# A change to a kernel

A Trainium2 kernel in Tile for eight cores. Each change is traced through the code before it is run; then its result is given, and at the end why.

## The inputs

From the reference program:

~~~python
D_MODEL = 1024
BATCH = 1
SEQ = 256
DEPTH = 2
DEC_BATCH = 1
DEC_SEQ = 2048
PAST_LEN = 256
GRID_W = 64
N_HEADS = 8
N_KV_HEADS = 2
HEAD_DIM = D_MODEL // 16
ATTN_W = N_HEADS * HEAD_DIM
KV_W = N_KV_HEADS * HEAD_DIM
CONV_W = D_MODEL // 4
POOL_W = D_MODEL // 4
POOL_WINDOWS = (2, 4, 8, 16)
POOL_GROUP = POOL_W // len(POOL_WINDOWS)
MIX_W = ATTN_W + CONV_W + POOL_W
SPLIT_SIZES = (ATTN_W, KV_W, KV_W, ATTN_W, CONV_W, CONV_W, CONV_W, CONV_W, POOL_W, POOL_W)
IN_W = sum(SPLIT_SIZES)
SPLIT_IDX = [int(i) for i in np.cumsum(SPLIT_SIZES)[:-1]]
CONV_K = 3
ROPE_THETA = 10000.0
Q_BLOCK = 128
EPS = 1e-6
kernel_name = "hybrid_dit_parallel_heads_step"
_drawn_inputs = setup_float32
def setup_float32(seed: int = 0) -> dict:
    key = jax.random.key(0)
    ks = jax.random.split(key, 20)
    f32 = jnp.float32
    nrm = lambda k, shape, s: jax.random.normal(k, shape, f32) * s
    return {
        "x_prompt": nrm(ks[0], (BATCH, SEQ, D_MODEL), 1.0),
        "x_sample": nrm(ks[1], (DEC_BATCH, DEC_SEQ, D_MODEL), 1.0),
        "cache_k": nrm(ks[2], (DEC_BATCH, DEPTH, PAST_LEN, N_KV_HEADS, HEAD_DIM), 1.0),
        "cache_v": nrm(ks[3], (DEC_BATCH, DEPTH, PAST_LEN, N_KV_HEADS, HEAD_DIM), 1.0),
        "c": nrm(ks[4], (DEC_BATCH, D_MODEL), 1.0),
        "c_ctx": nrm(ks[5], (D_MODEL,), 1.0),
        "norm_g": 1.0 + nrm(ks[6], (DEPTH, D_MODEL), 0.05),
        "w_ada": nrm(ks[7], (DEPTH, D_MODEL, 3 * D_MODEL), 0.5 * D_MODEL ** -0.5),
        "b_ada": nrm(ks[8], (DEPTH, 3 * D_MODEL), 0.02),
        "w_in": nrm(ks[9], (DEPTH, D_MODEL, IN_W), D_MODEL ** -0.5),
        "q_norm_g": 1.0 + nrm(ks[10], (DEPTH, HEAD_DIM), 0.05),
        "k_norm_g": 1.0 + nrm(ks[11], (DEPTH, HEAD_DIM), 0.05),
        "conv_w": nrm(ks[12], (DEPTH, CONV_K, CONV_W), CONV_K ** -0.5),
        "conv_b": nrm(ks[13], (DEPTH, CONV_W), 0.02),
        "pool_w": nrm(ks[14], (DEPTH, len(POOL_WINDOWS), POOL_GROUP, POOL_GROUP), POOL_GROUP ** -0.5),
        "pool_scale": 1.0 + nrm(ks[15], (DEPTH, POOL_W), 0.1),
        "w_out": nrm(ks[16], (DEPTH, MIX_W, D_MODEL), MIX_W ** -0.5),
        "final_g": 1.0 + nrm(ks[17], (D_MODEL,), 0.05),
    }
def setup_float32(seed=0):
    import zlib
    import numpy as np
    out = dict(_drawn_inputs(seed))
    spreads = {}
    factors = {'cache_k': 8.0, 'cache_v': 8.0, 'q_norm_g': 8.0, 'conv_b': 8.0, 'pool_scale': 4.511}
    for name, (base, spread) in spreads.items():
        noise = np.random.default_rng([zlib.crc32(name.encode()), seed]).standard_normal(out[name].shape)
        drawn = base * np.exp(spread * noise) if base else spread * noise
        out[name] = __import__('jax').numpy.asarray(drawn.astype(out[name].dtype))
    for name, factor in factors.items():
        out[name] = (out[name] * factor).astype(out[name].dtype)
    return out
def setup_inputs():
    return {k: jnp.asarray(v).astype(jnp.bfloat16) for k, v in setup_float32(0).items()}
~~~

## The kernel

This version passes the check below. Parts that the changes do not touch are left out, as marked.

~~~python
import numpy as np
import ml_dtypes
from concourse import mybir
import concourse.bass as bass
ACT = mybir.ActivationFunctionType
ALU = mybir.AluOpType
AX = mybir.AxisListType
BF = mybir.dt.bfloat16
F32 = mybir.dt.float32
NC = 8
TS, TP = 256, 32
T = TS + TP
SM, PR = slice(TP, T), slice(0, TP)
# ... lines 14 to 16 left out
GROUPS = [list(range(NC))]
# ... lines 18 to 34 left out
def _tables():
# ... lines 36 to 45 left out
    ic = np.zeros((NC, 128, 2, T), np.float32)
    for gi, win in enumerate((2, 4, 8, 16)):
        for nn, per, off in ((2048, TS, TP), (256, TP, 0)):
# ... lines 49 to 54 left out
    return cs, ic.reshape(NC * 128, 2 * T)
def kernel(tc, ins, outs):
# ... lines 57 to 62 left out
    def after(inst, dep, sync=False):
        kind = mybir.DependencyClass.Sync if sync else mybir.DependencyClass.NoSync
        tc.add_manual_dep(inst.ins, dep.ins.name, mybir.DependencyInfo(kind, mybir.DependencyReason.DATA),
                          reason="order")
    with (
# ... lines 68 to 70 left out
        tc.sbuf_pool(name="wk", bufs=2) as wk,
# ... lines 72 to 75 left out
    ):
        def psA(shape=(128, 2, 512), dt=F32):
            return pA.tile(list(shape), dt, name="psA", tag="A")
        def psM(shape=(128, 512), dt=F32):
            return pM.tile(list(shape), dt, name="psM", tag="M")
        def psV(shape=(128, 512), dt=F32):
            return pV.tile(list(shape), dt, name="psV", tag="V")
        def psP(shape=(128, 512), dt=F32):
            return pP.tile(list(shape), dt, name="psP", tag="P")
# ... lines 85 to 112 left out
        w_parts = {"kv": (512, 256), "q": (0, 512), "u": (2304, 256), "hc": (1280, 256), "cc": (1792, 256),
                   "za": (768, 512), "bc": (1536, 256), "zc": (2048, 256), "zp": (2560, 256)}
        w_place = {"u": ("wX", 0), "hc": ("wX", 256), "cc": ("wX", 512), "zp": ("wX", 768),
                   "za": ("wY", 0), "bc": ("wY", 512), "zc": ("wY", 768)}
        def load_w(l, W, big, names, gate=None):
            for nm in names:
# ... lines 119 to 129 left out
                if gate is not None:
                    after(d, gate, sync=True)
# ... lines 132 to 135 left out
        ps = psM((128, 512), BF)
# ... lines 137 to 142 left out
        nc.vector.tensor_scalar(ec[:], ec[:], 1.0, None, ALU.add)
# ... lines 144 to 148 left out
        nc.vector.tensor_tensor(csil[:, :, 1, :], s2v, csil[:, :, 0, :], ALU.subtract)
        cwh = pv[:, 22:42]
        def params():
            ps = psM((128, 512), BF)
# ... lines 153 to 157 left out
        def modulation(l, first=False):
            ps = psP()
# ... lines 160 to 164 left out
            if first:
# ... lines 166 to 168 left out
            nc.vector.tensor_tensor(ml[:], pj[:, :, 0, :],
                                    pv[:, 16 + 3 * l:19 + 3 * l].unsqueeze(2).to_broadcast([128, 3, 2]), ALU.add)
            last = nc.vector.tensor_tensor(ml[:], pj[:, :, 1, :], ml[:], ALU.add)
# ... lines 172 to 178 left out
            A = cst.tile([128, 8, 2], F32, name=f"A{l}")
            nc.vector.scalar_tensor_tensor(
                A[:], m24[:, 8:16, :], 1.0,
                pv[:, 8 * l:8 + 8 * l].unsqueeze(2).to_broadcast([128, 8, 2]), ALU.add, ALU.mult)
            return (A, m24[:, 0:8, :], m24[:, 16:24, :]), last
        m0, gate0 = modulation(0, first=True)
        mods = [m0]
        Ws, bigs = [{}, {}], [{}, {}]
        load_w(0, Ws[0], bigs[0], ["kv"])
        xT = cst.tile([128, 8, T], F32, name="xT")
        xps = []
        for hb in range(2):
            ps = psA((128, 4, 512), BF)
            for j in range(4):
                b = 4 * hb + j
                nc.tensor.transpose(ps[:, j, PR], xp[:, b * 128:(b + 1) * 128], ident[0:32, 0:32])
                for tb in range(2):
                    nc.tensor.transpose(ps[:, j, TP + tb * 128:TP + (tb + 1) * 128],
                                        xs[:, tb, b * 128:(b + 1) * 128], ident)
            nc.vector.tensor_copy(xT[:, 4 * hb:4 * hb + 4, :], ps[:, :, 0:T])
# ... lines 199 to 201 left out
        KP = [cst.tile([128, 8, TP], BF, name=f"KP_{l}") for l in range(2)]
        VP = [cst.tile([128, 8, TP], BF, name=f"VP_{l}") for l in range(2)]
        HG = [cst.tile([128, 10, 72], BF, name=f"HG_{l}") for l in range(2)]
        Q = [cst.tile([128, 4, TS], BF, name=f"Q{g}") for g in range(2)]
        QP = cst.tile([128, 4, TP], BF, name="QP")
        bdw = []
        def cache_loads(l, dep=None):
            kc = wk.tile([128, 2, 128], BF, name="kc")
# ... lines 210 to 215 left out
            for d in ds:
                if dep is not None:
                    after(d, dep, sync=True)
            return kc
        def cache_tiles(l, kc):
            ps = psP((128, 512), BF)
# ... lines 222 to 240 left out
        load_w(0, Ws[0], bigs[0], ["u", "hc", "cc", "za"], gate0)
        def score_limit():
            ps = psP((128, 4, 64))
# ... lines 244 to 248 left out
            nc.vector.tensor_scalar(lim[:], lim[:], 64.0, -SAFE, ALU.mult, ALU.add)
        lim = cst.tile([1, 2], F32, name="lim")
        def rstd(c0, c1, ps, sq_eng, src=None):
            n = c1 - c0
            for b in range(0, 8, 2):
                sq = wk.tile([128, 2, T], BF, name="sq")
                xv = xT[:, b:b + 2, c0:c1] if src is None else src[b // 4][:, b % 4:b % 4 + 2, c0:c1]
                if sq_eng is nc.scalar:
                    nc.scalar.activation(sq[:, :, 0:n], xv, ACT.Square)
                else:
                    sq_eng.tensor_tensor(sq[:, :, 0:n], xv, xv, ALU.mult)
                for j in range(2):
                    nc.tensor.matmul(ps[:, 0:n], lhsT=ones, rhs=sq[:, j, 0:n], start=(b + j == 0), stop=(b + j == 7))
            rs = wk.tile([128, T], F32, name="rs", bufs=1)
            nc.scalar.activation(rs[:, 0:n], ps[:, 0:n], ACT.Ln, scale=1.0 / 1024, bias=eps_t[:])
            nc.scalar.activation(rs[:, 0:n], rs[:, 0:n], ACT.Exp, scale=-0.5)
            return rs
        def silu(out, z, n):
            e = wk.tile([128, T], F32, name="esl")
# ... lines 268 to 271 left out
        CH = ((0, TP + 128), (TP + 128, T))
        class Layer:
            pass
        def make_layer(l):
            L = Layer()
            W = Ws[l]
            A, SH, GT = mods[l]
            st = {}
            def tiles():
                st["xn"] = lay.tile([128, 8, T], BF, name="xn")
                st["xlo"] = lay.tile([128, 8, TS], BF, name="xlo")
                st["mall"] = lay.tile([128, 2, 2, 4], BF, name="mall")
                st["VL"] = lay.tile([128, 2, 2, 65], BF, name="VL")
                st["KPl"] = lay.tile([128, 64], BF, name="KPl")
                nc.gpsimd.memset(st["VL"][:, :, :, 64:65], 1.0)
                st["KD"] = [[lay.tile([128, 128], BF, name=f"KD{g}{qb}") for g in range(2)] for qb in range(2)]
            def modulate(qb, rs, r0, xn_eng):
                xn = st["xn"]
                c0 = TP + qb * 128
                xm = wk.tile([128, 8, 128], F32, name="xm")
                for b in range(8):
                    nc.vector.scalar_tensor_tensor(xm[:, b], xT[:, b, c0:c0 + 128], A[:, b, 0:1],
                                                   rs[:, c0 - r0:c0 - r0 + 128], ALU.mult, ALU.mult)
                    if xn_eng is nc.scalar:
                        nc.scalar.activation(xn[:, b, c0:c0 + 128], xm[:, b], ACT.Identity, bias=SH[:, b, 0:1])
# ... lines 297 to 307 stand in the diff
                G.tensor_tensor(xq[:], xT[:, :, PR], rs[:, PR].unsqueeze(1).to_broadcast([128, 8, TP]), ALU.mult)
                G.tensor_tensor(xq[:], xq[:], A[:, :, 1:2].to_broadcast([128, 8, TP]), ALU.mult)
                G.tensor_tensor(st["xn"][:, :, PR], xq[:], SH[:, :, 1:2].to_broadcast([128, 8, TP]), ALU.add)
            def group_mm(out, lhs, rhs, first, start, stop):
                i = nc.tensor.matmul(out, lhsT=lhs, rhs=rhs, start=start, stop=stop, skip_group_check=True)
                if first is not None:
                    after(i, first)
                return i
            def headnorm(src, ss, n, gcol):
                sq = wk.tile([128, 512], BF, name="hsq")
                nc.scalar.activation(sq[:, 0:n], src, ACT.Square)
                nc.tensor.matmul(ss, lhsT=blk1, rhs=sq[:, 0:n], start=True, stop=True)
                hr = wk.tile([128, 512], F32, name="hr")
                nc.scalar.activation(hr[:, 0:n], ss, ACT.Ln, scale=1.0 / 64, bias=eps_t[:])
                nc.scalar.activation(hr[:, 0:n], hr[:, 0:n], ACT.Exp, scale=-0.5)
                st["last_hn"] = nc.vector.scalar_tensor_tensor(hr[:, 0:n], src, gcol, hr[:, 0:n], ALU.mult, ALU.mult)
                return hr
            def rope(hn, m, qb):
                n = m * 128
                cv = cs[:, 0:1, qb * 128:(qb + 1) * 128].to_broadcast([128, m, 128])
                sv = cs[:, 1:2, qb * 128:(qb + 1) * 128].to_broadcast([128, m, 128])
                sh = wk.tile([128, 4, 128], F32, name="sh", bufs=1)
                nc.vector.stream_shuffle(sh[:, 0:m, :].rearrange("p m t -> p (m t)"), hn[:, 0:n], SWAP)
                t1 = wk.tile([128, 4, 128], F32, name="t1")
                nc.gpsimd.tensor_tensor(t1[:, 0:m, :], hn[:, 0:n].rearrange("p (m t) -> p m t", m=m), cv, ALU.mult)
                nc.vector.tensor_tensor(sh[:, 0:m, :], sh[:, 0:m, :], sv, ALU.mult)
                nc.vector.tensor_tensor(t1[:, 0:m, :], t1[:, 0:m, :], sh[:, 0:m, :], ALU.add)
                return t1
            gk, gq = pv[:, 52 + l:53 + l], pv[:, 50 + l:51 + l]
            def kv(qb, bank):
                xn, VL, KD = st["xn"], st["VL"], st["KD"][qb]
                s0 = TP + qb * 128
                pk, pvv = bank(), bank()
                for k in range(8):
                    nc.tensor.matmul(pk[:, 0:128], lhsT=W["kv"][:, k, 0:128], rhs=xn[:, k, s0:s0 + 128],
                                     start=(k == 0), stop=(k == 7))
                for k in range(8):
                    nc.tensor.matmul(pvv[:, 0:128], lhsT=xn[:, k, s0:s0 + 128], rhs=W["kv"][:, k, 128:256],
                                     start=(k == 0), stop=(k == 7))
                nc.vector.tensor_copy(VL[:, qb, :, 0:64], pvv[:, 0:128].rearrange("p (g d) -> p g d", g=2))
                hn = headnorm(pk[:, 0:128], pk[:, 128:256], 128, gk)
                t1 = rope(hn, 1, qb)
                for g in range(2):
                    nc.scalar.copy(KD[g][64:128, :], t1[g * 64:g * 64 + 64, 0, :])
                    last = nc.vector.tensor_copy(KD[g][0:64, :], t1[g * 64:g * 64 + 64, 0, :])
                    nc.gpsimd.memset(KD[g][64:65, :], -1.0)
                return last
            def kv_prompt(bank):
                xn, KPl = st["xn"], st["KPl"]
                pk, pvp = bank(), bank()
                for k in range(8):
                    nc.tensor.matmul(pk[:, 0:TP], lhsT=W["kv"][:, k, 0:128], rhs=xn[:, k, PR],
                                     start=(k == 0), stop=(k == 7))
                for k in range(8):
                    nc.tensor.matmul(pvp[:, 0:TP], lhsT=W["kv"][:, k, 128:256], rhs=xn[:, k, PR],
                                     start=(k == 0), stop=(k == 7))
                nc.vector.tensor_copy(KPl[:, 32:64], pvp[:, 0:TP])
                hn = headnorm(pk[:, 0:TP], pk[:, 128:128 + TP], TP, gk)
                nc.vector.tensor_copy(KPl[:, 0:32], hn[:, 0:TP])
# ... lines 367 to 374 left out
            def exchange(halves):
                pairs = []
                for qb in halves:
                    r8 = slice(8 * qb, 8 * qb + 8)
                    for g in range(2):
                        pairs.append((KT[l][g][:, r8, :], st["KD"][qb][g][:]))
                    pairs.append((VA[l][:, r8, :, :].rearrange("p r g e -> p r (g e)"),
                                  st["VL"][:, qb].rearrange("p g e -> p (g e)")))
                send(pairs)
            def query(qb, bank):
                xn, xlo = st["xn"], st["xlo"]
                q0 = qb * 128
                pq, ss = bank(), bank()
                first = None
                for s in range(4):
                    for k in range(8):
                        i = group_mm(pq[:, s * 128:(s + 1) * 128], W["q"][:, k, s * 128:(s + 1) * 128],
                                     xn[:, k, TP + q0:TP + q0 + 128], first, first is None, False)
                        first = first or i
                    for k in range(8):
                        group_mm(pq[:, s * 128:(s + 1) * 128], W["q"][:, k, s * 128:(s + 1) * 128],
                                 xlo[:, k, q0:q0 + 128], first, False, k == 7)
                hn = headnorm(pq[:], ss[:], 512, gq)
                st["hn_inst"] = st["last_hn"]
                t1 = rope(hn, 4, qb)
                for g in range(2):
                    for par in range(2):
                        f = slice(64 * par, 64 * par + 64)
                        hi, lo = Q[g][0:64, par::2, q0:q0 + 128], Q[g][64:128, par::2, q0:q0 + 128]
                        nc.scalar.copy(hi, t1[f, 2 * g:2 * g + 2, :])
                        nc.vector.tensor_tensor(lo, t1[f, 2 * g:2 * g + 2, :], hi, ALU.subtract)
            def query_prompt(bank):
                xn = st["xn"]
                pq = bank()
                for s in range(4):
                    for k in range(8):
                        nc.tensor.matmul(pq[:, s * TP:(s + 1) * TP], lhsT=W["q"][:, k, s * 128:(s + 1) * 128],
                                         rhs=xn[:, k, PR], start=(k == 0), stop=(k == 7))
                hn = headnorm(pq[:, 0:128], pq[:, 128:256], 128, gq)
                hv = hn[:, 0:128].rearrange("p (s t) -> p s t", s=4)
                for g in range(2):
                    for par in range(2):
                        nc.gpsimd.tensor_copy(QP[64 * g:64 * g + 64, par::2, :],
                                              hv[64 * par:64 * par + 64, 2 * g:2 * g + 2, :])
            def set_max(qb, g, mb, bank):
# ... lines 420 to 423 left out
                nc.scalar.copy(Q[g][64:65, :, qb * 128:(qb + 1) * 128],
                                      mr[64:65, :].rearrange("p (h q) -> p h q", h=4))
            def cache_max(qb, bank, mbank, wide):
                mall = st["mall"]
                kk = [KT[l][g][0:64, 16:18, :].rearrange("p b k -> p (b k)") for g in range(2)]
                for g in range(2):
                    for h0 in ((0,) if wide else (0, 2)):
                        sp = bank()
                        nh = 4 if wide else 2
                        for h in range(h0, h0 + nh):
                            o = sp[:, h // 2, (h % 2) * 256:(h % 2) * 256 + 256] if wide else                                 sp[:, (h % 2) * 256:(h % 2) * 256 + 256]
                            nc.tensor.matmul(o, lhsT=Q[g][0:64, h, qb * 128:(qb + 1) * 128], rhs=kk[g],
                                             start=True, stop=True)
                        src = sp[:].rearrange("p a (b k) -> p (a b) k", b=2) if wide else                             sp[:].rearrange("p (b k) -> p b k", b=2)
                        nc.vector.tensor_reduce(mall[:, qb, g, h0:h0 + nh], src, AX.X, ALU.max)
                    set_max(qb, g, mall[:, qb, g, :], mbank)
            def check(bank):
                mn = lay.tile([128, 1], BF, name="mn")
                nc.vector.tensor_reduce(mn[:], st["mall"][:].rearrange("p a g h -> p (a g h)"), AX.X, ALU.min)
                pf = bank()
                nc.tensor.matmul(pf[0:1, 0:128], lhsT=mn[:], rhs=ident, start=True, stop=True)
                mf = lay.tile([1, 1], F32, name="mf")
                nc.vector.tensor_reduce(mf[:], pf[0:1, 0:128], AX.X, ALU.min)
                flag = lay.tile([1, 1], mybir.dt.int32, name="flag")
                nc.vector.tensor_tensor(flag[:], mf[:], lim[:, l:l + 1], ALU.is_lt)
                st["flag"] = flag
            def fallback():
                fv = nc.values_load(st["flag"][:], min_val=0, max_val=1)
                with tc.If(fv > 0):
                    for qb in range(2):
                        for g in range(2):
                            mp = wk.tile([128, 4, 3], F32, name="mp", bufs=1)
                            for h in range(4):
                                for ci, (b0, n) in enumerate(((0, 8), (8, 8), (16, 2))):
                                    sp = psA()
                                    for s in range((n + 3) // 4):
                                        m = min(4, n - 4 * s)
                                        nc.tensor.matmul(
                                            sp[:, s, 0:m * 128], lhsT=Q[g][0:64, h, qb * 128:(qb + 1) * 128],
                                            rhs=KT[l][g][0:64, b0 + 4 * s:b0 + 4 * s + m, :].rearrange(
                                                "p b k -> p (b k)"), start=True, stop=True)
                                    nc.vector.tensor_reduce(mp[:, h, ci:ci + 1], sp[:] if n == 8 else sp[:, 0, 0:256],
                                                            AX.XY if n == 8 else AX.X, ALU.max)
# ... lines 467 to 472 stand in the diff
                    nc.tensor.matmul(out, lhsT=W[w][:, k, b * 128:(b + 1) * 128], rhs=xn[:, k, c0:c1],
                                     start=(k == 0), stop=(k == 7))
            def halo_tiles():
                st["ue"] = lay.tile([128, 2, 320], BF, name="ue")
                st["ce"] = lay.tile([128, 2, 292], BF, name="ce")
                st["hsb"] = lay.tile([128, 2, T], BF, name="hsb")
            def uhc(c0, c1):
                ue, ce, hsb = st["ue"], st["ce"], st["hsb"]
                s0 = max(c0, TP)
                for b in range(2):
                    pu = psM()
                    proj(pu[:, 0:c1 - c0], "u", b, c0, c1)
                    nc.scalar.copy(ue[:, b, 8 + s0 - TP:8 + c1 - TP], pu[:, s0 - c0:c1 - c0])
                    if c0 == 0:
                        nc.scalar.copy(ue[:, b, 280:312], pu[:, PR])
                for b in range(2):
                    ph = psM()
                    proj(ph[:, 0:c1 - c0], "hc", b, c0, c1)
                    nc.scalar.copy(hsb[:, b, c0:c1], ph[:, 0:c1 - c0])
                    pc = psM()
                    proj(pc[:, 0:c1 - c0], "cc", b, c0, c1)
                    nc.vector.tensor_tensor(ce[:, b, 1 + s0 - TP:1 + c1 - TP], pc[:, s0 - c0:c1 - c0],
                                            hsb[:, b, s0:c1], ALU.mult)
                    if c0 == 0:
                        nc.vector.tensor_tensor(ce[:, b, 259:291], pc[:, PR], hsb[:, b, PR], ALU.mult)
            def halos():
                ue, ce = st["ue"], st["ce"]
                HL = lay.tile([128, 4, 18], BF, name="HL")
                for kind, (uc, cc_) in enumerate(((8, 1), (256, 256), (280, 259), (304, 290))):
                    nc.gpsimd.tensor_copy(HL[:, kind, 0:16].rearrange("p (b e) -> p b e", b=2), ue[:, :, uc:uc + 8])
                    nc.gpsimd.tensor_copy(HL[:, kind, 16:18].rearrange("p (b e) -> p b e", b=2),
                                          ce[:, :, cc_:cc_ + 1])
                send([(HG[l][:, 1:9, :], HL[:].rearrange("p k e -> p (k e)")),
                      (KP[l][:], st["KPl"][:, 0:32]), (VP[l][:], st["KPl"][:, 32:64])])
            def gate_tile(w, nb):
                st["s" + w] = lay.tile([128, nb, T], BF, name="s" + w)
            def gate(w, nb, c0, c1):
                for b in range(nb):
                    pz = psM()
                    proj(pz[:, 0:c1 - c0], w, b, c0, c1)
# ... lines 513 to 530 stand in the diff
                    pt = wk.tile([128, 2, 512], BF, name="pt", bufs=4)
                    nc.scalar.activation(pt[:], s_ps[:], ACT.Exp, scale=0.125)
# ... lines 533 to 542 stand in the diff
                nc.vector.tensor_tensor(on[:], po[:, :, 0:64], rl[:].unsqueeze(2).to_broadcast([128, 4, 64]),
                                        ALU.mult)
# ... lines 545 to 550 stand in the diff
                    srcv = HG[l][:, bass.ds(pid + slot, 1), kind * 18:(kind + 1) * 18]
                    nc.vector.tensor_copy(ue[:, :, ucol:ucol + 8],
                                          srcv[:, 0, 0:16].rearrange("p (b e) -> p b e", b=2))
                    nc.vector.tensor_copy(ce[:, :, ccol:ccol + 1],
                                          srcv[:, 0, 16:18].rearrange("p (b e) -> p b e", b=2))
                cv = lay.tile([128, 2, 290], BF, name="cv")
                for b in range(2):
                    w = [cwh[:, l * 6 + k * 2 + b:l * 6 + k * 2 + b + 1] for k in range(3)]
                    cb = cwh[:, 12 + l * 2 + b:13 + l * 2 + b]
                    nc.vector.tensor_scalar(cv[:, b, :], ce[:, b, 1:291], w[1], cb, ALU.mult, ALU.add)
                    nc.vector.scalar_tensor_tensor(cv[:, b, :], ce[:, b, 0:290], w[0], cv[:, b, :], ALU.mult, ALU.add)
                    nc.vector.scalar_tensor_tensor(cv[:, b, :], ce[:, b, 2:292], w[2], cv[:, b, :], ALU.mult, ALU.add)
                    pb = psM()
                    proj(pb[:, 0:T], "bc", b, 0, T)
                    for lo, hi, clo in ((TP, T, 0), (0, TP, 258)):
                        tb_ = wk.tile([128, TS], BF, name="cvb")
                        n = hi - lo
                        nc.vector.tensor_tensor(tb_[:, 0:n], pb[:, lo:hi], cv[:, b, clo:clo + n], ALU.mult)
                        nc.gpsimd.tensor_tensor(mix[:, 4 + b, lo:hi], tb_[:, 0:n], szc[:, b, lo:hi], ALU.mult)
            def pool():
                ue, mix, szp = st["ue"], st["mix"], st["szp"]
                dd = lay.tile([128, 2, T], BF, name="dd")
# ... lines 573 to 575 left out
                G.tensor_tensor(sA[:, :, 0:319], ue[:, :, 0:319], ue[:, :, 1:320], ALU.add)
                G.tensor_tensor(sB[:, :, 0:317], sA[:, :, 0:317], sA[:, :, 2:319], ALU.add)
                wsum = lay.tile([128, 2, T], F32, name="wsum")
                def put(p0, b, src, half):
                    for lo, n, c0 in ((TP, TS, 8), (0, TP, 280)):
# ... lines 581 to 584 left out
                G.tensor_tensor(sA[:, 1, 0:313], sB[:, 1, 0:313], sB[:, 1, 4:317], ALU.add)
                put(0, 1, sA, 4)
                G.tensor_tensor(sB[:, 1, 0:305], sA[:, 1, 0:305], sA[:, 1, 8:313], ALU.add)
                put(64, 1, sB, 8)
                for lo, n, c0 in ((TP, TS, 8), (0, TP, 280)):
                    G.tensor_tensor(dd[:, :, lo:lo + n], wsum[:, :, lo:lo + n], ue[:, :, c0:c0 + n], ALU.subtract)
                for b in range(2):
                    pp = psM()
                    nc.tensor.matmul(pp[:, 0:T], lhsT=bdw[l][:, b, :], rhs=dd[:, b, :], start=True, stop=True)
                    nc.vector.scalar_tensor_tensor(mix[:, 6 + b, :], pp[:, 0:T],
                                                   cwh[:, 16 + l * 2 + b:17 + l * 2 + b], szp[:, b, :],
                                                   ALU.mult, ALU.mult)
            def prompt():
                mix, sza = st["mix"], st["sza"]
                kvps = psP((128, 4, 128), BF)
# ... lines 600 to 607 left out
                for g in range(2):
                    r = slice(64 * g, 64 * g + 64)
                    sp = psP((128, 256))
                    nc.tensor.matmul(sp[:], lhsT=QP[r, :, :].rearrange("p h q -> p (h q)"), rhs=KP[l][r, :, :],
                                     start=True, stop=True)
                    nm = wk.tile([128, 1], F32, name="nm")
                    nc.vector.tensor_reduce(nm[:], sp[:], AX.X, ALU.max)
                    nc.vector.tensor_scalar(nm[:], nm[:], -0.125, None, ALU.mult)
                    pp_ = wk.tile([128, 256], BF, name="ppr")
                    lsum = wk.tile([128, 1], F32, name="lsum")
                    nc.scalar.activation(pp_[:], sp[:], ACT.Exp, scale=0.125, bias=nm[:], accum_out=lsum[:])
                    tp = psP((128, 2, 128), BF)
                    for b in range(2):
                        nc.tensor.transpose(tp[:, b, :], pp_[:, b * 128:(b + 1) * 128], ident)
                    pts = wk.tile([128, 2, 128], BF, name="pts")
                    nc.vector.tensor_copy(pts[:], tp[:])
                    op = psP((128, 64))
# ... lines 625 to 627 left out
                    rl = wk.tile([128, 1], F32, name="rlp")
                    nc.vector.reciprocal(rl[:], lsum[:])
                    o2 = wk.tile([128, 128], BF, name="o2")
# ... lines 631 to 635 left out
                    oc = psP((128, 64))
                    nc.tensor.matmul(oc[:], lhsT=o2[:], rhs=sel, start=True, stop=True)
                    nc.vector.tensor_tensor(mix[:, 2 * g:2 * g + 2, PR], oc[:].rearrange("p (b q) -> p b q", b=2),
                                            sza[:, 2 * g:2 * g + 2, PR], ALU.mult)
            def outproj_a():
                mix = st["mix"]
                c0, c1 = CH[0]
                for b in range(8):
                    py = psM()
                    for k in range(8):
                        nc.tensor.matmul(py[:, c0:c1], lhsT=W["out"][:, k, b * 128:(b + 1) * 128],
                                         rhs=mix[:, k, c0:c1], start=(k == 0), stop=(k == 7))
                    nc.vector.scalar_tensor_tensor(xT[:, b, TP:c1], py[:, TP:c1], GT[:, b, 0:1], xT[:, b, TP:c1],
                                                   ALU.mult, ALU.add)
                    nc.vector.scalar_tensor_tensor(xT[:, b, PR], py[:, PR], GT[:, b, 1:2], xT[:, b, PR],
                                                   ALU.mult, ALU.add)
            def outproj_b(banks):
                mix = st["mix"]
                c0, c1 = CH[1]
                firsts = [None, None]
                ks = (0, 1, 4, 5, 6, 7, 2, 3)
                for part in (ks[:6], ks[6:]):
                    for b in range(8):
                        for k in part:
                            o = banks[b // 4][:, (b % 4) * 128:(b % 4) * 128 + 128]
                            i = group_mm(o, W["out"][:, k, b * 128:(b + 1) * 128], mix[:, k, c0:c1], firsts[b // 4],
                                         firsts[b // 4] is None, k == 3)
                            firsts[b // 4] = firsts[b // 4] or i
                for b in range(8):
# ... lines 665 to 671 stand in the diff
            c0, c1 = CH[tb]
            s0 = max(c0, TP)
            rs = rstd(c0, c1, bank(), sq_eng)
            yT = lay.tile([128, 8, 128], BF, name="yT", tag="xn")
            yTp = lay.tile([128, 8, TP], BF, name="yTp")
            for b in range(8):
                nc.vector.scalar_tensor_tensor(yT[:, b, :], xT[:, b, s0:c1], pv[:, 42 + b:43 + b],
                                               rs[:, s0 - c0:c1 - c0], ALU.mult, ALU.mult)
                if tb == 0:
                    nc.vector.scalar_tensor_tensor(yTp[:, b, :], xT[:, b, PR], pv[:, 42 + b:43 + b], rs[:, PR],
                                                   ALU.mult, ALU.mult)
            ps = bank((128, 8, 128), BF)
            for b in range(8):
                nc.tensor.transpose(ps[:, b, :], yT[:, b, :], ident)
            yt = lay.tile([128, 1280 if tb == 0 else 1024], BF, name=f"yt{tb}", tag=("sA", "sB")[tb])
            nc.vector.tensor_copy(yt[:, 0:1024], ps[:].rearrange("p b c -> p (b c)"))
            yg = wts.tile([128, 8, 1024], BF, name=f"yg{tb}", tag=("wX", "wY")[tb])
            dsts, srcs = [yg[:]], [yt[:, 0:1024]]
            if tb == 0:
# ... lines 691 to 695 left out
                ygp = lay.tile([128, 8, 256], BF, name="ygp", tag="xlo")
# ... lines 697 to 702 left out
                    inc += cc.remote_dma_broadcast_einops(d, s, remote_sem=recv, repeat="R p f -> S p R f")
                cc.wait_inc(recv, inc, acquire=dsts)
            nc.sync.dma_start(out=o_ys[0].rearrange("(r b p) d -> b p r d", r=8, b=2)[tb], in_=yg[:])
            if tb == 0:
                dst = o_yp[0].rearrange("(r t) (hb b c) -> b t r hb c", r=8, hb=2, b=4)
                for b in range(4):
                    for hb in range(2):
                        nc.sync.dma_start(out=dst[b][:, :, hb, :],
                                          in_=ygp[b * 32:(b + 1) * 32, :, hb * 128:(hb + 1) * 128])
        def two(t):
            it = iter((t[:, 0, :], t[:, 1, :]))
            return lambda: next(it)
        L0 = make_layer(0)
        L0.tiles()
        rs0 = rstd(0, T, psV(), nc.scalar, xps)
        xmA = L0.modulate(0, rs0, 0, nc.scalar)
        L0.kv(0, two(psA()))
# ... lines 720 to 735 stand in the diff
        ic = cst.tile([128, 2, T], F32, name="ic")
        gated(ic[:], ic_d[bass.ds(pid * 128, 128), :].rearrange("p (a t) -> p a t", a=2), gq0)
        pool_weights(0, gq0)
        wada.append(wts.tile([128, 8, 384], BF, name="wada", tag="wada"))
        gated(wada[1][:], ins["w_ada"][1].rearrange("(k p) c -> p k c", p=128), gq0)
# ... lines 741 to 759 stand in the diff
        L0.conv()
        L0.gate("zp", 2, 0, T)
        L0.pool()
        L0.prompt()
        m1, _ = modulation(1)
# ... lines 765 to 818 stand in the diff
~~~

## The check

Each version is built for the chip and then run in the instruction-level simulator with its race detector on. The run must end, and the outputs must be finite and agree with the reference within bounds. A version can fail by a data race, a semaphore race, a deadlock, NaN or inf, wrong values, a read of memory that it has not written, or a refusal by the build. The simulator fills memory that was never written with NaN and refuses most reads of bytes that still belong to an earlier tile. Tile gives a tile its slot at its first write; tiles of one tag take their slots in the order in which the code first writes them, while other ready work may be reordered; a deadlock over slots is found when the kernel is built. The race detector takes semaphore waits and drains, with what follows from them, as order. Queue order serves between TensorE's matmuls and transposes, except in the row-tile case below; on another engine it does not order a compute instruction's write after an earlier compute instruction's read, whatever the distance. It also counts as data races, when nothing orders them, two engines on one PSUM bank and 32-partition quadrant, reads included; two matmuls from different row tiles of one tiling mode into one bank and quadrant; and two Pool instructions in which different Q7 cores both read or both write the same 16 partitions, the cores being counted from each operand's start partition. A wait on an engine's compute instruction covers its earlier compute instructions. Most reads of SBUF or PSUM bytes last written under another tensor's name are refused, padding included.

## Change 1, to the kernel above

~~~diff
--- before.py
+++ after.py
@@ -297,11 +297,15 @@
                     else:
                         xn_eng.tensor_scalar(xn[:, b, c0:c0 + 128], xm[:, b], SH[:, b, 0:1], None, ALU.add)
                 return xm
-            def low_part(qb, xm):
+            def low_part(qb, xm, share):
                 c0 = TP + qb * 128
                 for b in range(8):
-                    nc.vector.scalar_tensor_tensor(st["xlo"][:, b, qb * 128:qb * 128 + 128], xm[:, b], SH[:, b, 0:1],
-                                                   st["xn"][:, b, c0:c0 + 128], ALU.add, ALU.subtract)
+                    xl, xh = st["xlo"][:, b, qb * 128:qb * 128 + 128], st["xn"][:, b, c0:c0 + 128]
+                    if share and b >= 5:
+                        nc.gpsimd.tensor_tensor(xm[:, b], xm[:, b], xh, ALU.subtract)
+                        nc.gpsimd.tensor_scalar(xl, xm[:, b], SH[:, b, 0:1], None, ALU.add)
+                    else:
+                        nc.vector.scalar_tensor_tensor(xl, xm[:, b], SH[:, b, 0:1], xh, ALU.add, ALU.subtract)
             def modulate_prompt(rs):
                 xq = wk.tile([128, 8, TP], F32, name="xq", bufs=1)
                 G = nc.gpsimd
@@ -467,6 +471,8 @@
                             mb = wk.tile([128, 4], BF, name="mb", bufs=1)
                             nc.vector.tensor_reduce(mb[:], mp[:], AX.X, ALU.max)
                             set_max(qb, g, mb, psM)
+                    for g in range(2):
+                        unit(0, g)
             def proj(out, w, b, c0, c1):
                 xn = st["xn"]
                 for k in range(8):
@@ -513,18 +519,14 @@
                     silu(st["s" + w][:, b, c0:c1], pz[:, 0:c1 - c0], c1 - c0)
             def mix_tile():
                 st["mix"] = lay.tile([128, 8, T], BF, name="mix")
-            def unit(qb, g, between=None):
-                mix = st["mix"]
-                qs = slice(qb * 128, (qb + 1) * 128)
-                ms = slice(TP + qb * 128, TP + (qb + 1) * 128)
+            def unit_part(qb, g, blocks):
                 vb = psV()
                 po = vb[:, 0:260].rearrange("p (h e) -> p h e", h=4)
-                ot = vb[:, 320:448].bitcast(BF).rearrange("p (b q) -> p b q", b=2)
+                qs = slice(qb * 128, (qb + 1) * 128)
                 first = None
-                order = [16, 17] + list(range(16))
-                for jp in range(9):
+                for jp in range(0, len(blocks), 2):
                     s_ps = psA()
-                    js = order[2 * jp:2 * jp + 2]
+                    js = blocks[jp:jp + 2]
                     for s, j in enumerate(js):
                         nc.tensor.matmul(s_ps[:, s, :], lhsT=KT[l][g][:, j, :], rhs=Q[g][:, :, qs],
                                          start=True, stop=True)
@@ -533,10 +535,21 @@
                     for s, j in enumerate(js):
                         for h in range(4):
                             i = group_mm(po[:, h, :], pt[:, s, h * 128:(h + 1) * 128], VA[l][:, j, g, :], first,
-                                         first is None, jp == 8 and s == 1)
+                                         first is None, j == blocks[-1])
                             first = first or i
-                if between is not None:
-                    between()
+                return vb
+            def unit_save(vb):
+                sv = wk.tile([128, 260], F32, name="sv")
+                nc.vector.tensor_copy(sv[:], vb[:, 0:260])
+                return sv
+            def unit_finish(qb, g, vb, sv=None):
+                mix = st["mix"]
+                ms = slice(TP + qb * 128, TP + (qb + 1) * 128)
+                po = vb[:, 0:260].rearrange("p (h e) -> p h e", h=4)
+                ot = vb[:, 320:448].bitcast(BF).rearrange("p (b q) -> p b q", b=2)
+                if sv is not None:
+                    nc.vector.tensor_tensor(sv[:], sv[:], vb[:, 0:260], ALU.add)
+                    po = sv[:].rearrange("p (h e) -> p h e", h=4)
                 rl = wk.tile([128, 4], F32, name="rl")
                 nc.vector.reciprocal(rl[:], po[:, :, 64])
                 on = wk.tile([128, 4, 64], BF, name="on")
@@ -545,6 +558,9 @@
                 for b in range(2):
                     nc.tensor.transpose(ot[:, b, :], on[:, 2 * b:2 * b + 2, :].rearrange("p h d -> p (h d)"), ident)
                 nc.vector.tensor_tensor(mix[:, 2 * g:2 * g + 2, ms], ot, st["sza"][:, 2 * g:2 * g + 2, ms], ALU.mult)
+            KEYS = [16, 17] + list(range(16))
+            def unit(qb, g):
+                unit_finish(qb, g, unit_part(qb, g, KEYS))
             def conv():
                 ue, ce, mix, szc = st["ue"], st["ce"], st["mix"], st["szc"]
                 for slot, kind, ucol, ccol in ((0, 1, 0, 0), (2, 0, 264, 257), (0, 3, 272, 258), (2, 2, 312, 291)):
@@ -665,7 +681,7 @@
                     nc.vector.scalar_tensor_tensor(xT[:, b, c0:c1], banks[b // 4][:, (b % 4) * 128:(b % 4) * 128 + 128],
                                                    GT[:, b, 0:1], xT[:, b, c0:c1], ALU.mult, ALU.add)
             for k_, f in list(locals().items()):
-                if callable(f) or k_ == "st":
+                if callable(f) or k_ in ("st", "KEYS"):
                     setattr(L, k_, f)
             return L
         def final(tb, bank, sq_eng):
@@ -720,16 +736,13 @@
         xmB = L0.modulate(1, rs0, 0, nc.scalar)
         L0.kv(1, two(psA()))
         L0.exchange((0, 1))
-        L0.low_part(0, xmA)
-        L0.low_part(1, xmB)
+        L0.low_part(0, xmA, True)
         cache_tiles(0, kc0)
         L0.query(0, two(psA()))
         gq0 = L0.st["hn_inst"]
-        L0.query(1, two(psA()))
-        L0.cache_max(0, psA, psV, True)
-        L0.cache_max(1, psA, psV, True)
+        L0.cache_max(0, psA, psP, True)
+        L0.low_part(1, xmB, True)
         score_limit()
-        L0.check(psV)
         load_w(0, Ws[0], bigs[0], ["zc", "bc", "zp"], gq0)
         def gated(out, in_, dep):
             after(nc.sync.dma_start(out=out, in_=in_), dep, sync=True)
@@ -741,19 +754,27 @@
         load_w(0, Ws[0], bigs[0], ["out"], gq0)
         kc1 = cache_loads(1, gq0)
         pool_weights(1, gq0)
+        L0.mix_tile()
+        v00 = L0.unit_part(0, 0, L0.KEYS)
+        L0.query(1, psM)
+        L0.cache_max(1, psM, psP, False)
+        L0.check(psP)
+        L0.gate_tile("za", 4)
+        L0.gate("za", 4, *CH[0])
+        L0.unit_finish(0, 0, v00)
+        L0.unit(0, 1)
         L0.modulate_prompt(rs0)
-        L0.kv_prompt(psM)
+        L0.kv_prompt(psP)
         L0.halo_tiles()
         L0.uhc(0, T)
         L0.halos()
-        L0.gate_tile("za", 4)
-        L0.gate("za", 4, 0, T)
         L0.query_prompt(psP)
         L0.fallback()
         load_w(1, Ws[1], bigs[1], ["kv", "q", "u", "hc", "cc", "za", "bc", "zc", "zp"])
-        L0.mix_tile()
-        L0.unit(0, 0)
-        L0.unit(0, 1)
+        v10 = L0.unit_part(1, 0, L0.KEYS)
+        L0.gate("za", 4, *CH[1])
+        L0.unit_finish(1, 0, v10)
+        L0.unit(1, 1)
         L0.gate_tile("zc", 2)
         L0.gate_tile("zp", 2)
         L0.gate("zc", 2, 0, T)
@@ -765,54 +786,51 @@
         mods.append(m1)
         cache_tiles(1, kc1)
         L1 = make_layer(1)
-        L0.unit(1, 0)
-        L0.unit(1, 1)
         L0.outproj_a()
         L1.tiles()
         rs1 = rstd(*CH[0], psM(), nc.gpsimd)
         xmA = L1.modulate(0, rs1, 0, nc.gpsimd)
         L1.kv(0, psM)
         L1.exchange((0,))
-        L1.low_part(0, xmA)
+        L1.low_part(0, xmA, False)
         L1.query(0, psM)
-        L1.cache_max(0, psM, psM, False)
-        L1.modulate_prompt(rs1)
-        ob = psA()
-        L0.outproj_b((ob[:, 0, :], ob[:, 1, :]))
-        rs2 = rstd(*CH[1], psV(), nc.scalar)
+        L1.cache_max(0, psM, psP, False)
+        L0.outproj_b((psM(), psM()))
+        rs2 = rstd(*CH[1], psP(), nc.scalar)
         xmB = L1.modulate(1, rs2, CH[1][0], nc.scalar)
-        L1.kv(1, two(psA()))
+        L1.gate_tile("za", 4)
+        L1.gate("za", 4, *CH[0])
+        L1.kv(1, psM)
+        gk1 = L1.st["last_hn"]
         L1.exchange((1,))
-        L1.low_part(1, xmB)
-        L1.query(1, two(psA()))
+        L1.mix_tile()
+        sv = [L1.unit_save(L1.unit_part(0, g, L1.KEYS[0:10])) for g in range(2)]
+        L1.low_part(1, xmB, True)
+        for g in range(2):
+            L1.unit_finish(0, g, L1.unit_part(0, g, L1.KEYS[10:18]), sv[g])
+        L1.query(1, psM)
         gq1 = L1.st["hn_inst"]
-        L1.cache_max(1, psA, psV, True)
-        L1.check(psV)
+        L1.cache_max(1, psM, psP, False)
+        L1.check(psP)
         load_w(1, Ws[1], bigs[1], ["out"], gq1)
         L1.halo_tiles()
-        L1.kv_prompt(psM)
-        L1.uhc(*CH[0])
-        L1.gate_tile("za", 4)
-        L1.gate("za", 4, *CH[0])
-        L1.uhc(*CH[1])
+        L1.modulate_prompt(rs1)
+        L1.kv_prompt(psP)
+        L1.uhc(0, T)
         L1.halos()
+        L1.query_prompt(psP)
         L1.gate("za", 4, *CH[1])
+        L1.fallback()
+        L1.unit(1, 0)
         L1.gate_tile("zc", 2)
+        L1.gate_tile("zp", 2)
         L1.gate("zc", 2, 0, T)
-        L1.query_prompt(psP)
-        L1.fallback()
-        L1.mix_tile()
-        L1.unit(0, 0)
-        L1.unit(0, 1)
         L1.conv()
-        L1.gate_tile("zp", 2)
         L1.gate("zp", 2, 0, T)
         L1.pool()
         L1.prompt()
-        L1.unit(1, 0)
-        L1.unit(1, 1)
         L1.outproj_a()
         final(0, psM, nc.gpsimd)
-        ob = psA()
-        L1.outproj_b((ob[:, 0, :], ob[:, 1, :]))
-        final(1, psV, nc.scalar)
+        L1.unit(1, 1)
+        L1.outproj_b((psM(), psM()))
+        final(1, psP, nc.scalar)
~~~

### Trace

1. Hunks in order.
 - `low_part(qb, xm, share)`: for b >= 5 with `share`, two Pool ops, with `xm` updated in place.
 - `fallback`: `unit(0, g)` for both g added inside the If.
 - `unit` is split into `unit_part` (one V tile), `unit_save` (new wk tag `sv`, F32, 260 wide) and `unit_finish`; `KEYS` is a new name.
 - The `setattr` filter also takes `KEYS`.
 - L0 schedule: `query(1)`, `cache_max(1)` and `check` move behind `unit_part(0, 0)`. `gate("za")` is split into CH[0] and CH[1]. `modulate_prompt(rs0)` moves behind the first units. `kv_prompt` takes psP.
 - L1 schedule: `outproj_b` takes two M tiles. `modulate_prompt(rs1)` moves far behind `rs2`. `gate("za", 4, *CH[0])` moves up. The units of qb 0 run in two key parts. `unit(1, 1)` goes behind `final(0)`.

2. Pool `low_part`. `nc.gpsimd.tensor_tensor(xm[:, b], xm[:, b], xh, ALU.subtract)` reads SBUF F32 and BF16 and writes SBUF. The second op, with the pointer scalar `SH[:, b, 0:1]`, has the form that `xn_eng.tensor_scalar` already runs on Pool in L1. Does any core read another core's partitions? Both ops start at partition 0 over 128 partitions, so core k keeps 16k..16k+15. The values: (xm - xn) + SH against (xm + SH) - xn is a rounding difference only. The in-place write comes after the ACT read of `xm` in `modulate`, a dependency through tile accesses that Tile turns into a wait.

3. `unit_part` on KEYS. There are 18 blocks, so jp = 0, 2, ..., 16. The first trip takes 16, 17; a middle trip (jp=8) takes 6, 7; the last takes 14, 15. `j == blocks[-1]` holds only for 15, on all four h. Only the very first matmul has `first is None`, so it alone clears the bank; the later columns find clear bits and overwrite, then add. This is the idiom the Trainium skill's PSUM page allows: `first_mm` once per bank, with disjoint columns. For KEYS[0:10] the last block is 7; for KEYS[10:18], 8..15, it is 15. Both lengths are even, so `pt` is full on each trip.

4. `unit_finish` with `sv`. `tensor_tensor(sv, sv, vb[:, 0:260], ALU.add)` has one PSUM input, which is legal. The transposes into `vb[:, 320:448]` depend on `on`, which depends on that add, so PE and DVE do not meet in the bank. Two `sv` tiles are live at once and `wk` has `bufs=2`, which fits. It adds about 2 KiB per partition; the total cannot be formed from the printed lines.

5. Do the V, M and P tiles lock up? `v00` holds V while `query(1, psM)`, `cache_max(1, psM, psP, False)`, `check(psP)` and `gate` (psM) run; none takes V. `kv_prompt(psP)` takes `pk, pvp = bank(), bank()`. If P had one slot, `pvp` would need `pk` released. The headnorm of `pk` does not depend on `pvp`, so it may go first and free the slot. No cycle is printed.

6. `rs` has `bufs=1`. In L1, `rs2 = rstd(*CH[1], psP(), nc.scalar)` now precedes `L1.modulate_prompt(rs1)`, so the first write of `rs2` waits for the Pool multiply `G.tensor_tensor(xq[:], xT[:, :, PR], rs[:, PR]...)`. Does that multiply wait on `rs2` in turn? It reads `xT` columns 0:32, written by `L0.outproj_a`, plus `rs1` and the single `xq` slot, last used in L0. None needs `rs2`, so as ready work it can be moved ahead. The lines of `send` are left out, so whether an exchange would hold it back cannot be read here. On the printed lines this is not a cycle.

7. The fallback's `unit(0, g)` reads `sza` columns TP..TP+128, Q and `mix`. In both layers `gate("za", 4, *CH[0])` and `mix_tile` come earlier. `KEYS` is bound before any call. The recomputed `mix` replaces the earlier one before `outproj_a`.

8. Moved reads: who writes `xn` before the new `gate("za", 4, *CH[0])`? `CH = ((0, TP + 128), (TP + 128, T))`, so CH[0] is columns 0..160. `gate` calls `proj(pz[:, 0:c1 - c0], w, b, c0, c1)`, and `proj` feeds `rhs=xn[:, k, c0:c1]`, so each of 4 x 8 matmuls reads `xn[:, k, 0:160]`, including the prompt columns 0:32.

9. Writers of `xn` in L0 before that call: `modulate(0)` has c0 = 32 + 0, so it writes 32:160; `modulate(1)` has c0 = 160, so it writes 160:288. Columns 0:32 are written only by `G.tensor_tensor(st["xn"][:, :, PR], xq[:], SH...)` in `modulate_prompt`. `tiles()` makes `xn` with no memset; its only memset is on `VL`. Does `modulate_prompt(rs0)` come first? The new order is `L0.gate("za", 4, *CH[0])`, `L0.unit_finish(0, 0, v00)`, `L0.unit(0, 1)`, then `L0.modulate_prompt(rs0)`. The old order had `modulate_prompt(rs0)` before `gate("za", 4, 0, T)`. Tile orders accesses as the code traces them, so the later write becomes a write after that read and cannot rescue it.

10. Does something hide it? `silu(st["s" + w][:, b, c0:c1], pz[...])` writes `sza[:, b, 0:160]` from columns that include the unwritten ones. `gate("za", 4, *CH[1])` covers only 160:288, so `sza[:, :, PR]` is never recomputed. `prompt` multiplies by `sza[:, 2 * g:2 * g + 2, PR]` into `mix`, which reaches the prompt output.

11. L1 repeats it: `L1.gate("za", 4, *CH[0])` precedes `L1.modulate_prompt(rs1)`, again with a fresh `xn` tile whose columns 0:32 are unwritten or still hold earlier bytes.

12. Remaining places. `KEYS[0:10]` needs blocks 16, 17 and 0..7, which `exchange((0,))` covers; `KEYS[10:18]` comes after `exchange((1,))`. `outproj_a` before `unit(1, 1)` reads only mix columns 0..160, and `unit(1, 1)` writes 160:288. These close.

13. Weighing: the gate's read of unwritten `xn[:, :, 0:32]` in L0 is certain on every schedule and is met before anything in L1. The `rs` slot order is only a possibility at build. The forecast is a read of memory that was never written; seen further on, the same fault would be NaN in `sza` and the prompt output.

Verdict before the run: it reads memory that it has not written, or goes out of bounds (chance of passing: 4 in 100).

### Result

The version read memory that it had not written, or went out of bounds.

~~~text
concourse.bass_interp.WorkerFailure: Worker process crashed during simulation: 1 (exit code 1), 3 (exit code 1), 4 (exit code 1), 5 (exit code 1), 6 (exit code 1), 7 (exit code 1), 8 (exit code 1)
Worker 1 raised RuntimeError: Attempt to read data for sbuf tensor xn_268 (id: 45) accessed memory that's partially uninitialized
(The other workers' errors are in this exception's `raised`, and on stderr.)
~~~

## Trying a fix

Steps 8, 9 and 11 found this: `xn_268` is an `xn` tile whose columns 0:32 are unwritten at the CH[0] gate. Both `modulate_prompt` calls must precede that gate. Placing the L1 call before `outproj_b` also frees `rs1` before `rs2`.

~~~diff
--- before.py
+++ after.py
@@ -760,9 +760,9 @@
         L0.cache_max(1, psM, psP, False)
         L0.check(psP)
+        L0.modulate_prompt(rs0)
         L0.gate_tile("za", 4)
         L0.gate("za", 4, *CH[0])
         L0.unit_finish(0, 0, v00)
         L0.unit(0, 1)
-        L0.modulate_prompt(rs0)
         L0.kv_prompt(psP)
         L0.halo_tiles()
@@ -796,4 +796,5 @@
         L1.query(0, psM)
         L1.cache_max(0, psM, psP, False)
+        L1.modulate_prompt(rs1)
         L0.outproj_b((psM(), psM()))
         rs2 = rstd(*CH[1], psP(), nc.scalar)
@@ -815,5 +816,4 @@
         load_w(1, Ws[1], bigs[1], ["out"], gq1)
         L1.halo_tiles()
-        L1.modulate_prompt(rs1)
         L1.kv_prompt(psP)
         L1.uhc(0, T)
~~~

Each CH[0] gate now reads 0:32 from `modulate_prompt` and 32:160 from `modulate(0)`. The L1 call needs only `rs1` and prompt columns of `xT` that `outproj_a` wrote. No tile is added and the one `rs` slot has a straight order. What remains is a fault hidden behind the early stop, in the split units or in the unit inside the If; their printed reads and columns close. Chance of passing: 77 in 100.

The patched version passed the check.

The pass confirms that the two moves cure the fault in this check; the patched version was not run on a chip. Given up is the later place of `modulate_prompt`. "must precede" is too strong: gating 32:160 first and 0:32 later would also do. "needs only `rs1` and prompt columns of `xT`" is false: the L1 call also reads `A` and `SH`. No run tested either move alone.

## Why change 1 failed

The deciding rule, no read of unwritten bytes, is the checker's, shown by its message. Before the change, each layer traced `modulate_prompt` ahead of its first `za` gate, so the matmuls waited for the prompt columns. A chip would be harmed too, by the code: `sza[:, :, PR]` would come from leftover bytes, and `prompt` multiplies it into `mix`. This is not run on a chip.

The trace in hindsight. The trace's forecast was right, for the right cause. Steps 8 to 10 decided it, and their numbers hold when recounted. Two details elsewhere are false, and nothing turns on them. Step 7 has `unit(0, g)` read `mix`, but it only writes it. Step 12 has `exchange((0,))` cover blocks 16 and 17, but `r8` gives it only blocks 0..7; 16 and 17 are the blocks that `cache_max` reads as the cache's.

Step 5 supposed a single P slot, and the pool lines are left out; step 4 could not form the space total for the same reason. Step 6 left open whether the single `rs` slot could lock up with `rs1` read late, `send` being unprinted. The patched version traces that read before `rs2`, but the failing version settles its own order: a deadlock over slots is found when the kernel is built, and this version got as far as the simulation. The patched version keeps the Pool split, the key parts, `sv` and the P tiles, so its pass closes the doubts about them in this check.

The second place, step 11 in L1, is also repaired in the patched version.

To carry over. When a call that reads a column range is moved ahead of others, list the writers of each part of that range, and check that for each part the write whose value the read needs is traced before the read, the prompt columns included. The same list is due when a writer is moved behind a read.
